# A change to a kernel

A Trainium2 kernel in Tile. Each change is traced through the code before it is run; then its result is given, and at the end why.

## The inputs

From the reference program:

~~~python
D_MODEL = 1024
BATCH = 1
SEQ = 512
DEPTH = 1
DEC_BATCH = 1
DEC_SEQ = 64
PAST_LEN = 128
CHUNK = 64
Q_BLOCK = 128
ROPE_THETA = 10000.0
NORM_EPS = 1e-6
NEG_INF = -1e30
MIX_WIDTH = D_MODEL
DIFF_HEADS = 4
DIFF_HEAD_DIM = 64
DIFF_WIDTH = DIFF_HEADS * 2 * DIFF_HEAD_DIM
MLA_HEADS = 4
MLA_Q_LORA = 256
MLA_KV_LORA = 128
MLA_NOPE = 128
MLA_ROPE = 64
MLA_V = 128
MLA_WIDTH = MLA_HEADS * MLA_V
MLA_SCALE = (MLA_NOPE + MLA_ROPE) ** -0.5
OFF_DQ = 0
OFF_DK = OFF_DQ + DIFF_WIDTH
OFF_DV = OFF_DK + DIFF_WIDTH
OFF_CQ = OFF_DV + DIFF_WIDTH
OFF_CKV = OFF_CQ + MLA_Q_LORA
OFF_KR = OFF_CKV + MLA_KV_LORA
IN_COLS = OFF_KR + MLA_ROPE
D_FF = 2816
CONV_W = 3
kernel_name = "hymba_diff_mla_convffn_stream_step"
_drawn_inputs = setup_inputs
def setup_inputs(seed: int = 0) -> dict:
    key = jax.random.key(seed)
    ks = jax.random.split(key, 32)
    f32 = jnp.float32
    def nrm(k, shape, scale=1.0):
        return jax.random.normal(k, shape, f32) * scale
    def gain(k, shape):
        return 1.0 + 0.05 * jax.random.normal(k, shape, f32)
    return {
        "x_prompt": nrm(ks[0], (BATCH, SEQ, D_MODEL)),
        "x_sample": nrm(ks[1], (DEC_BATCH, DEC_SEQ, D_MODEL)),
        "cache_diff_k": nrm(ks[2], (DEPTH, DEC_BATCH, PAST_LEN, DIFF_HEADS, 2, DIFF_HEAD_DIM)),
        "cache_diff_v": nrm(ks[3], (DEPTH, DEC_BATCH, PAST_LEN, DIFF_HEADS, 2 * DIFF_HEAD_DIM)),
        "cache_mla_ckv": nrm(ks[4], (DEPTH, DEC_BATCH, PAST_LEN, MLA_KV_LORA)),
        "cache_mla_krope": nrm(ks[5], (DEPTH, DEC_BATCH, PAST_LEN, MLA_ROPE)),
        "state_conv": nrm(ks[6], (DEPTH, DEC_BATCH, CONV_W - 1, D_FF)),
        "g_attn": gain(ks[7], (DEPTH, D_MODEL)),
        "w_in": nrm(ks[8], (DEPTH, D_MODEL, IN_COLS), D_MODEL ** -0.5),
        "lambda_q1": nrm(ks[9], (DEPTH, DIFF_HEAD_DIM), 0.1),
        "lambda_k1": nrm(ks[10], (DEPTH, DIFF_HEAD_DIM), 0.1),
        "lambda_q2": nrm(ks[11], (DEPTH, DIFF_HEAD_DIM), 0.1),
        "lambda_k2": nrm(ks[12], (DEPTH, DIFF_HEAD_DIM), 0.1),
        "g_diff_sub": gain(ks[13], (DEPTH, 2 * DIFF_HEAD_DIM)),
        "g_q_lora": gain(ks[14], (DEPTH, MLA_Q_LORA)),
        "w_q_b": nrm(ks[15], (DEPTH, MLA_Q_LORA, MLA_HEADS * (MLA_NOPE + MLA_ROPE)), MLA_Q_LORA ** -0.5),
        "g_kv_lora": gain(ks[16], (DEPTH, MLA_KV_LORA)),
        "w_kv_b": nrm(ks[17], (DEPTH, MLA_KV_LORA, MLA_HEADS * (MLA_NOPE + MLA_V)), MLA_KV_LORA ** -0.5),
        "w_out": nrm(ks[18], (DEPTH, MIX_WIDTH, D_MODEL), MIX_WIDTH ** -0.5),
        "g_ffn": gain(ks[19], (DEPTH, D_MODEL)),
        "w_up": nrm(ks[20], (DEPTH, D_MODEL, 2 * D_FF), D_MODEL ** -0.5),
        "w_conv": nrm(ks[21], (DEPTH, CONV_W, D_FF), CONV_W ** -0.5),
        "b_conv": nrm(ks[22], (DEPTH, D_FF), 0.01),
        "w_down": nrm(ks[23], (DEPTH, D_FF, D_MODEL), D_FF ** -0.5),
        "g_final": gain(ks[24], (D_MODEL,)),
    }
def setup_inputs(seed=0):
    import zlib
    import numpy as np
    out = dict(_drawn_inputs(seed))
    spreads = {}
    factors = {'lambda_q1': 18.539,
     'lambda_k1': 36.357,
     'g_q_lora': 8.0,
     'b_conv': 8.0,
     'lambda_q2': 8.0,
     'lambda_k2': 8.0}
    for name, (base, spread) in spreads.items():
        noise = np.random.default_rng([zlib.crc32(name.encode()), seed]).standard_normal(out[name].shape)
        drawn = base * np.exp(spread * noise) if base else spread * noise
        out[name] = __import__('jax').numpy.asarray(drawn.astype(out[name].dtype))
    for name, factor in factors.items():
        out[name] = (out[name] * factor).astype(out[name].dtype)
    return out
~~~

## The kernel

This version passes the check below.

~~~python
import math
from contextlib import ExitStack
import numpy as np
import concourse.bacc as bacc
import concourse.bass as bass
import concourse.tile as tile
from concourse import mybir
from concourse._compat import with_exitstack
from concourse.bass_utils import run_bass_kernel_spmd
F32 = mybir.dt.float32
F32R = mybir.dt.float32r
AF = mybir.ActivationFunctionType
ALU = mybir.AluOpType
AX = mybir.AxisListType
P = 128
D = 1024
KD = D // P
SEQ = 512
DEC = 64
PAST = 128
T = SEQ + DEC
TK = SEQ + PAST + DEC
HEADS = 4
DFF = 2816
NJ = DFF // P
CHUNK = 64
EPS = 1e-6
NEG = -1e30
LAM0 = 0.8 - 0.6 * math.exp(0.0)
MSCALE = 192.0 ** -0.5
DSCALE = 64.0 ** -0.5
GRP = ((0, 256), (256, 320))
SEGS = (4, 4, 4, 3, 3, 4)
V_GA, V_GF, V_GO = 0, 8, 16
V_GQ, V_GKV, V_GS = 24, 26, 27
V_CW, V_CB, V_ST = 28, 94, 116
V_LAM = 160
V_N = 160 + 256
@with_exitstack
def stream_step(ctx: ExitStack, tc: tile.TileContext, i, o):
    nc = tc.nc
    sb = ctx.enter_context(tc.tile_pool(name="sb", bufs=1))
    ps = ctx.enter_context(tc.tile_pool(name="ps", bufs=1, space=bass.MemoryType.PSUM))
    PS_BUFS = {"acc": 2, "S": 3, "T": 2, "O": 1}
    def psum(tag, name):
        return ps.tile([P, 512], F32, tag=tag, bufs=PS_BUFS[tag], name=name)
    def tmp(name, shape=(P, 580), tag="t", bufs=4, dt=F32):
        return sb.tile(list(shape), dt, tag=tag, bufs=bufs, name=name)
    def small(name, n, tag="sm"):
        return sb.tile([P, n], F32, tag=tag, bufs=16 if tag == "sm" else 8, name=name)
    def tt(out, a, b, op, eng=None):
        (eng or nc.vector).tensor_tensor(out=out, in0=a, in1=b, op=op)
    def stt(out, a, s, b, op0, op1):
        nc.vector.scalar_tensor_tensor(out=out, in0=a, scalar=s, in1=b, op0=op0, op1=op1)
    def split(hi, lo, src, eng=None):
        nc.scalar.copy(out=hi, in_=src)
        tt(lo, src, hi.bitcast(F32), ALU.subtract, eng)
    class Weights:
        def __init__(self, src, n, name):
            self.raw = sb.tile([P, 1024], F32, tag="wraw", bufs=3, name=name + "r")
            nc.sync.dma_start(out=self.raw[:, :n], in_=src)
            self.n = n
            self.name = name
            self.hi = self.lo = None
        def split(self, eng=None):
            n = self.n
            self.hi = sb.tile([P, 1024], F32R, tag="whi", bufs=4, name=self.name + "h")
            self.lo = sb.tile([P, 1024], F32R, tag="wlo", bufs=4, name=self.name + "l")
            split(self.hi[:, :n], self.lo[:, :n], self.raw[:, :n], eng)
            return self
    def mm3(out, w, wcols, x, xcols, k, first, last):
        wh, wl = w.hi[:, wcols], w.lo[:, wcols]
        xh, xl = x[0][k][:, xcols], x[1][k][:, xcols]
        nc.tensor.matmul(out, lhsT=wh, rhs=xh, start=first, stop=False)
        nc.tensor.matmul(out, lhsT=wh, rhs=xl, start=False, stop=False)
        nc.tensor.matmul(out, lhsT=wl, rhs=xh, start=False, stop=last)
    def gemm(out, w, woff, x, ks, xcols, m=P):
        for n, k in enumerate(ks):
            mm3(out, w, slice(woff + n * m, woff + (n + 1) * m), x, xcols, k,
                n == 0, n == len(ks) - 1)
    def quarters(name, dt=F32R):
        tiles = [sb.tile([P, 4, T], dt, tag="X", bufs=4, name=f"{name}{n}") for n in range(2)]
        return [tiles[k // 4][:, k % 4] for k in range(KD)], tiles
    vec = sb.tile([P, V_N], F32, tag="vec", name="vec")
    nc.sync.dma_start(out=vec, in_=i["vec"])
    ident = sb.tile([P, P], F32, tag="ident", name="ident")
    ones = sb.tile([P, P], F32, tag="ones", name="ones")
    mhalf = sb.tile([P, 1], F32, tag="mhalf", name="mhalf")
    nc.vector.memset(ones, 1.0)
    nc.vector.memset(mhalf, -0.5)
    def rsqrt_small(out, ms):
        tt(out, ms, mhalf[:ms.shape[0]].broadcast_to(list(ms.shape)), ALU.pow, nc.gpsimd)
    def norm_cols(sqs, cn, n, tag="acc", out=None):
        nt = (cn + P - 1) // P
        pc = psum(tag, "ncol")
        for t in range(nt):
            w = min(P, cn - t * P)
            for m, sq in enumerate(sqs):
                nc.tensor.matmul(pc[:w, t:t + 1], lhsT=sq[:, t * P:t * P + w], rhs=ones[:, 0:1],
                                 start=(m == 0), stop=(m == len(sqs) - 1))
        return norm_tail(pc, cn, n, out)
    def norm_tail(pc, cn, n, out=None):
        nt = (cn + P - 1) // P
        full = cn // P
        ms = small("ms", nt, "sn")
        if full < nt:
            nc.gpsimd.memset(ms[:, full:nt], 1.0)
            nc.vector.tensor_scalar(out=ms[:cn - full * P, full:nt], in0=pc[:cn - full * P, full:nt],
                                    scalar1=1.0 / n, scalar2=EPS, op0=ALU.mult, op1=ALU.add)
        nc.vector.tensor_scalar(out=ms[:, :full], in0=pc[:, :full], scalar1=1.0 / n, scalar2=EPS,
                                op0=ALU.mult, op1=ALU.add)
        rc = out if out is not None else small("rc", nt, "sn")
        rsqrt_small(rc[:, :nt], ms)
        return rc
    def spread(rc, c0, cn, tag="acc"):
        nt = (cn + P - 1) // P
        diag = tmp("diag", (P, 3, P), tag="ob", bufs=3)
        tt(diag[:, :nt, :], ident.unsqueeze(1).broadcast_to([P, nt, P]),
           rc[:, c0 // P:c0 // P + nt].unsqueeze(2).broadcast_to([P, nt, P]), ALU.mult)
        pb = psum(tag, "rbc")
        nc.tensor.matmul(pb[:, :cn], lhsT=ones, rhs=diag.rearrange("p a b -> p (a b)")[:, :cn],
                         start=True, stop=True)
        return pb
    warm = small("warm", 1)
    nc.scalar.activation(out=warm, in_=ones[:, 0:1], func=AF.Exp)
    (xh, xht), (xl, xlt) = quarters("xh"), quarters("xl")
    X = (xh, xl)
    xraw = sb.tile([P, KD, T], F32, tag="X3", name="xraw")
    w_k = []
    for k in range(KD):
        nc.sync.dma_start(out=xraw[:, k, :], in_=i["xT"][:, k, :])
        if k in (0, 3):
            w_k.append(Weights(i["w_in"][len(w_k)], 1024, f"wk{k}"))
    w_q = [Weights(i["w_in"][2], 1024, "wq0")]
    nc.sync.dma_start(out=ident, in_=i["ident"])
    sqt = sb.tile([P, KD, T], F32, tag="M", bufs=2, name="sqt")
    for k in range(KD):
        g = vec[:, V_GA + k:V_GA + k + 1]
        nc.scalar.activation(out=xh[k], in_=xraw[:, k, :], func=AF.Copy, scale=g)
        stt(xl[k], xraw[:, k, :], g, xh[k].bitcast(F32), ALU.mult, ALU.subtract)
        if k in (0, 3):
            w_k[k // 3].split()
        if k % 2 == 0:
            nc.scalar.activation(out=sqt[:, k, :], in_=xraw[:, k, :], func=AF.Square)
        else:
            tt(sqt[:, k, :], xraw[:, k, :], xraw[:, k, :], ALU.mult, nc.gpsimd)
            tt(sqt[:, k - 1, :], sqt[:, k - 1, :], sqt[:, k, :], ALU.add)
    cs = []
    for name in ("cos", "sin"):
        raw = tmp(name)
        nc.sync.dma_start(out=raw[:, :T], in_=i[name])
        cs.append(raw)
    w_q[0].split()
    w_q.append(Weights(i["w_in"][3], 1024, "wq1").split(nc.gpsimd))
    r_col = sb.tile([P, 5], F32, tag="rcol", name="r_col")
    norm_cols([sqt[:, k, :] for k in range(0, KD, 2)], T, D, "O", r_col)
    r_bc = sb.tile([P, T], F32, tag="r", name="r_bc")
    tabs = [tmp(name + "r", tag="rtab", bufs=2) for name in ("cos", "sin")]
    for c0, cn in GRP:
        pb = spread(r_col, c0, cn, "S")
        for n in range(2):
            tt(tabs[n][:, c0:c0 + cn], cs[n][:, c0:c0 + cn], pb[:, :cn], ALU.mult)
        nc.scalar.copy(out=r_bc[:, c0:c0 + cn], in_=pb[:, :cn])
    lv = vec[:, V_LAM:V_LAM + 256].rearrange("p (a b d) -> p a b d", a=2, b=2)
    lprod = tmp("lprod", (P, 2, 64), tag="rd", bufs=2)
    tt(lprod, lv[:, :, 0, :], lv[:, :, 1, :], ALU.mult)
    lsum = small("lsum", 2)
    nc.vector.tensor_reduce(out=lsum, in_=lprod, axis=AX.X, op=ALU.add)
    lexp = small("lexp", 2)
    nc.scalar.activation(out=lexp, in_=lsum, func=AF.Exp)
    nlam = sb.tile([P, 1], F32, tag="nlam", name="nlam")
    tt(nlam, lexp[:, 1:2], lexp[:, 0:1], ALU.subtract)
    nc.vector.tensor_scalar(out=nlam, in0=nlam, scalar1=-LAM0, scalar2=None, op0=ALU.add)
    gsub = sb.tile([P, 1], F32, tag="gsub", name="gsub")
    nc.vector.tensor_scalar(out=gsub, in0=vec[:, V_GS:V_GS + 1], scalar1=1.0 - LAM0, scalar2=None,
                            op0=ALU.mult)
    qkT = sb.tile([P, HEADS, T + TK], F32, tag="X3", name="qkT")
    qT = qkT[:, :, :T]
    kT = qkT[:, :, T:]
    vd = sb.tile([P, 6, 512], F32, tag="vd", name="vd")
    nc.sync.dma_start(out=kT[:, :, SEQ:SEQ + PAST], in_=i["c_dk"])
    nc.sync.dma_start(out=vd[:, 4, :], in_=i["c_dv"])
    def rope_evac(pa, c0, cn, ctab, stab, scale):
        out = []
        for tab in (ctab, stab):
            pr = tmp("pr", (P, 320), tag="rp", bufs=4)
            if scale is None:
                tt(pr[:, :cn], pa[:, :cn], tab[:, c0:c0 + cn], ALU.mult)
            else:
                stt(pr[:, :cn], pa[:, :cn], scale, tab[:, c0:c0 + cn], ALU.mult, ALU.mult)
            out.append(pr)
        return out
    def rope_pair(ws, x, ks, ctab, stab, stA, stB, scale, tags=("acc", "acc")):
        for g, (c0, cn) in enumerate(GRP):
            prods = []
            for n in range(2):
                acc = psum(tags[g], f"rp{n}")
                gemm(acc[:, :cn], ws[n], 0 if ws[0] is not ws[1] else n * len(ks) * P, x, ks,
                     slice(c0, c0 + cn))
                prods.append(rope_evac(acc, c0, cn, ctab, stab, scale))
            (ac, as_), (bc, bs) = prods
            tt(stA[:, c0:c0 + cn], ac[:, :cn], bs[:, :cn], ALU.subtract)
            tt(stB[:, c0:c0 + cn], bc[:, :cn], as_[:, :cn], ALU.add)
    def qk_pair(ws, pair, is_k, tags=("acc", "acc")):
        st = [tmp(f"st{n}") for n in range(2)]
        rope_pair(ws, X, range(KD), tabs[0], tabs[1], st[0], st[1], None if is_k else DSCALE, tags)
        for n in range(2):
            for hm in range(4):
                h, m = 2 * pair + hm // 2, hm % 2
                rows = slice(64 * m + 32 * n, 64 * m + 32 * n + 32)
                src = st[n][32 * hm:32 * hm + 32, :]
                if is_k:
                    nc.sync.dma_start(out=kT[rows, h, 0:SEQ], in_=src[:, 0:SEQ])
                    nc.sync.dma_start(out=kT[rows, h, SEQ + PAST:TK], in_=src[:, SEQ:T])
                else:
                    nc.sync.dma_start(out=qT[rows, h, :], in_=src[:, :T])
            if is_k:
                nc.sync.dma_start(out=o["kd"][2 * pair + n], in_=st[n][:, :T])
    def load_pair(idx):
        return [Weights(i["w_in"][idx + n], 1024, f"wi{idx + n}").split() for n in range(2)]
    qk_pair(w_k, 0, True, ("acc", "S"))
    qk_pair(w_q, 0, False, ("T", "acc"))
    lat = sb.tile([P, 2 * (2 * T + TK)], F32R, tag="M", bufs=2, name="lat")
    cq = lat[:, :4 * T].rearrange("p (s k t) -> p s k t", s=2, k=2)
    ckv = lat[:, 4 * T:].rearrange("p (s t) -> p s t", s=2)
    CQ = tuple([cq[:, n, k] for k in range(2)] for n in range(2))
    def latent(ws, n, gcol, outs, store):
        raws = []
        for w in ws:
            c = tmp("lc")
            for c0, cn in GRP:
                acc = psum("acc", "lacc")
                gemm(acc[:, :cn], w, 0, X, range(KD), slice(c0, c0 + cn))
                tt(c[:, c0:c0 + cn], acc[:, :cn], r_bc[:, c0:c0 + cn], ALU.mult)
            raws.append(c)
        for c0, cn in GRP:
            sqs = []
            for m, c in enumerate(raws):
                sq = tmp("lsq", (P, 320), tag="rp", bufs=4)
                nc.scalar.activation(out=sq[:, :cn], in_=c[:, c0:c0 + cn], func=AF.Square)
                sqs.append(sq)
            pb = spread(norm_cols(sqs, cn, n, "O"), 0, cn, "O")
            for m, c in enumerate(raws):
                stt(c[:, c0:c0 + cn], c[:, c0:c0 + cn], vec[:, gcol + m:gcol + m + 1], pb[:, :cn],
                    ALU.mult, ALU.mult)
        for m, c in enumerate(raws):
            for hi, lo, src in outs(m, c):
                split(hi, lo, src)
            if store is not None:
                nc.sync.dma_start(out=store, in_=c[:, :T])
    latent([Weights(i["w_in"][8 + n], 1024, f"wcq{n}").split() for n in range(2)], 256, V_GQ,
           lambda m, c: [(cq[:, 0, m, :], cq[:, 1, m, :], c[:, :T])], None)
    latent([Weights(i["w_in"][10], 1024, "wckv").split()], 128, V_GKV,
           lambda m, c: [(ckv[:, 0, 0:SEQ], ckv[:, 1, 0:SEQ], c[:, 0:SEQ]),
                         (ckv[:, 0, SEQ + PAST:TK], ckv[:, 1, SEQ + PAST:TK], c[:, SEQ:T])], o["ckv"])
    cc = tmp("cc", (P, P), tag="rd", bufs=2)
    nc.sync.dma_start(out=cc, in_=i["c_ckv"])
    split(ckv[:, 0, SEQ:SEQ + PAST], ckv[:, 1, SEQ:SEQ + PAST], cc)
    wv = [Weights(i["w_v"][n], 1024, f"wv{n}").split() for n in range(4)]
    xs = sb.tile([P, KD, P], F32R, tag="xs", name="xs")
    for n in range(2):
        nc.vector.tensor_copy(out=xs[:, 4 * n:4 * n + 4, 0:DEC], in_=xht[n][:, :, SEQ:T])
        nc.vector.tensor_copy(out=xs[:, 4 * n:4 * n + 4, DEC:P], in_=xlt[n][:, :, SEQ:T])
    for t in range(5):
        acc = psum("acc", "pv")
        for k in range(KD):
            wh = wv[k // 2].hi[:, (k % 2) * 512:(k % 2) * 512 + 512]
            wl = wv[k // 2].lo[:, (k % 2) * 512:(k % 2) * 512 + 512]
            a = xs[:, k, :] if t == 4 else xh[k][:, t * P:(t + 1) * P]
            nc.tensor.matmul(acc, lhsT=a, rhs=wh, start=(k == 0), stop=False)
            nc.tensor.matmul(acc, lhsT=a, rhs=wl, start=False, stop=(t == 4 and k == KD - 1))
            if t < 4:
                nc.tensor.matmul(acc, lhsT=xl[k][:, t * P:(t + 1) * P], rhs=wh, start=False,
                                 stop=(k == KD - 1))
        if t < 4:
            nc.scalar.activation(out=vd[:, t, :], in_=acc, func=AF.Copy, scale=r_col[:, t:t + 1])
        else:
            dst = vd[:DEC, 5, :]
            nc.scalar.copy(out=dst, in_=acc[DEC:P])
            tt(dst, dst, acc[:DEC], ALU.add)
            nc.scalar.activation(out=dst, in_=dst, func=AF.Copy, scale=r_col[:DEC, 4:5])
    nc.sync.dma_start(out=o["vp"], in_=vd[:, 0:4, :])
    nc.sync.dma_start(out=o["vs"], in_=vd[:DEC, 5, :])
    mixd = sb.tile([P, 2, HEADS, T], F32R, tag="M", bufs=2, name="mixd")
    def softmax(S, np_, nk, b, name):
        if b is not None:
            nc.vector.memset(S[0:64, nk - 64:nk], NEG)
        nmax = small("nmax", 1)
        nc.vector.tensor_reduce(out=nmax[:np_], in_=S[:np_, :nk], axis=AX.X, op=ALU.max, negate=True)
        p = sb.tile([P, 512], F32, tag="P", bufs=4, name=name)
        s = small("s", 1)
        nc.scalar.activation(out=p[:np_, :nk], in_=S[:np_, :nk], func=AF.Exp, bias=nmax[:np_],
                             accum_out=s[:np_])
        rs = small("rs", 1)
        nc.vector.reciprocal(out=rs[:np_], in_=s[:np_])
        return p, rs
    def transposed(a, nk, name):
        pt_ps = psum("T", "tp")
        pt = sb.tile([P, 512], F32, tag="PT", bufs=3, name=name)
        nb = (nk + P - 1) // P
        for n in range(nb):
            w = min(P, nk - n * P)
            nc.tensor.transpose(out=pt_ps[:w, n * P:n * P + P], in_=a[:, n * P:n * P + w],
                                identity=ident)
        full = nk // P * P
        nc.scalar.copy(out=pt[:, :full], in_=pt_ps[:, :full])
        if full < nk:
            nc.scalar.copy(out=pt[:nk - full, full:full + P], in_=pt_ps[:nk - full, full:full + P])
        return pt
    def diff_probs(score, nk, b):
        pr = []
        for m in range(2):
            S = psum("S", f"S{m}")
            score(S, m)
            pr.append(softmax(S, P, nk, b, f"p{m}"))
        (p0, r0), (p1, r1) = pr
        c1 = small("c1", 1)
        tt(c1, r1, nlam, ALU.mult)
        nc.vector.tensor_scalar(out=p0[:, :nk], in0=p0[:, :nk], scalar1=r0, scalar2=None, op0=ALU.mult)
        stt(p0[:, :nk], p1[:, :nk], c1, p0[:, :nk], ALU.mult, ALU.add)
        return transposed(p0, nk, "aT")
    def diff_block(h, b):
        nk = P * (b + 1)
        def score(S, m):
            nc.tensor.matmul(S[:, :nk], lhsT=qT[64 * m:64 * m + 64, h, b * P:(b + 1) * P],
                             rhs=kT[64 * m:64 * m + 64, h, 0:nk], start=True, stop=True)
        return diff_probs(score, nk, b)
    def diff_sample(pair):
        nk = PAST + DEC
        def score(S, m):
            for e in range(2):
                h = 2 * pair + e
                nc.tensor.matmul(S[64 * e:64 * e + 64, :nk], lhsT=qT[64 * m:64 * m + 64, h, SEQ:T],
                                 rhs=kT[64 * m:64 * m + 64, h, SEQ:TK], start=True, stop=True)
        return diff_probs(score, nk, None)
    def av_block(O, ocols, v, h, b, pt):
        for n in range(b + 1):
            nc.tensor.matmul(O[:, ocols], lhsT=v[:, n, h * P:(h + 1) * P], rhs=pt[:, n * P:(n + 1) * P],
                             start=(n == 0), stop=(n == b))
    def av_sample(O, ocols, v, h, pt):
        e = h % 2
        nc.tensor.matmul(O[:, ocols], lhsT=v[:, 4, h * P:(h + 1) * P], rhs=pt[:, 64 * e:64 * e + 64],
                         start=True, stop=False)
        nc.tensor.matmul(O[:, ocols], lhsT=v[:DEC, 5, h * P:(h + 1) * P],
                         rhs=pt[:DEC, P + 64 * e:P + 64 * e + 64], start=False, stop=True)
    def diff_norm(O, n, store):
        width = n * P
        ss = small("oss", n)
        for c in range(n):
            sq = tmp("osq", (P, P), tag="rd", bufs=2)
            nc.scalar.activation(out=sq, in_=O[:, c * P:(c + 1) * P], func=AF.Square,
                                 accum_out=ss[:, c:c + 1])
        ms = small("oms", n)
        nc.vector.tensor_scalar(out=ms, in0=ss, scalar1=1.0 / P, scalar2=EPS, op0=ALU.mult, op1=ALU.add)
        rn = small("orn", n)
        rsqrt_small(rn, ms)
        ob = sb.tile([P, 512], F32, tag="PT", bufs=3, name="ob")
        tt(ob[:, :width].rearrange("p (a b) -> p a b", b=P), O[:, :width].rearrange("p (a b) -> p a b", b=P),
           rn.unsqueeze(2).broadcast_to([P, n, P]), ALU.mult)
        ot = psum("T", "ot")
        for c in range(n):
            nc.tensor.transpose(out=ot[:, c * P:(c + 1) * P], in_=ob[:, c * P:(c + 1) * P], identity=ident)
        for hi, lo, cols in store:
            nc.scalar.activation(out=hi, in_=ot[:, cols], func=AF.Copy, scale=gsub)
            stt(lo, ot[:, cols], gsub, hi.bitcast(F32), ALU.mult, ALU.subtract)
    def av_tokens(O, orow, ocols, pts, n):
        for m, (lhsT, rhs) in enumerate(pts):
            nc.tensor.matmul(O[orow, ocols], lhsT=lhsT, rhs=rhs, start=(m == 0), stop=(m == n - 1))
    def diff_head(h):
        O = psum("O", "O")
        hc = slice(h * P, (h + 1) * P)
        for b in range(4):
            pt = diff_block(h, b)
            av_tokens(O, slice(0, P), slice(b * P, b * P + P),
                      [(pt[:, n * P:(n + 1) * P], vd[:, n, hc]) for n in range(b + 1)], b + 1)
        diff_norm(O, 4, [(mixd[:, 0, h, 0:SEQ], mixd[:, 1, h, 0:SEQ], slice(0, SEQ))])
    def diff_pair(pair):
        diff_head(2 * pair)
        diff_head(2 * pair + 1)
        pt = diff_sample(pair)
        O = psum("O", "Os")
        for e in range(2):
            h = 2 * pair + e
            hc = slice(h * P, (h + 1) * P)
            av_tokens(O, slice(64 * e, 64 * e + 64), slice(0, P),
                      [(pt[:, 64 * e:64 * e + 64], vd[:, 4, hc]),
                       (pt[:DEC, P + 64 * e:P + 64 * e + 64], vd[:DEC, 5, hc])], 2)
        diff_norm(O, 1, [(mixd[:, 0, 2 * pair + e, SEQ:T], mixd[:, 1, 2 * pair + e, SEQ:T],
                          slice(64 * e, 64 * e + 64)) for e in range(2)])
    diff_pair(0)
    qk_pair(load_pair(4), 1, True)
    qk_pair(load_pair(6), 1, False)
    wkr = Weights(i["w_kr"], 512, "wkr").split()
    krr = tmp("krr")
    for c0, cn in GRP:
        acc = psum("acc", "kracc")
        gemm(acc[:DEC, :cn], wkr, 0, X, range(KD), slice(c0, c0 + cn), m=DEC)
        nc.scalar.copy(out=krr[:DEC, c0:c0 + cn], in_=acc[:DEC, :cn])
    qn = sb.tile([P, HEADS, T], F32, tag="X", bufs=4, name="qn")
    qr = sb.tile([P, HEADS * T], F32R, tag="X", bufs=4, name="qr")
    qrp = qr[:, :HEADS * SEQ].rearrange("p (h t) -> p h t", h=HEADS)
    qrs = qr[:, HEADS * SEQ:]
    kr = sb.tile([P, 2, TK], F32R, tag="X", bufs=4, name="kr")
    knp = sb.tile([P, HEADS, SEQ], F32, tag="X", bufs=4, name="knp")
    kns = sb.tile([P, HEADS, PAST + DEC], F32, tag="kns", name="kns")
    krs = tmp("krs")
    nc.sync.dma_start(out=krs[0:32, :T], in_=krr[32:64, :T])
    nc.sync.dma_start(out=krs[32:64, :T], in_=krr[0:32, :T])
    ck, sk = tabs[0], tabs[1]
    kro = tmp("kro")
    tt(kro[:DEC, :T], krr[:DEC, :T], ck[:DEC, :T], ALU.mult)
    tt(krs[:DEC, :T], krs[:DEC, :T], sk[:DEC, :T], ALU.mult)
    tt(kro[0:32, :T], kro[0:32, :T], krs[0:32, :T], ALU.subtract)
    tt(kro[32:64, :T], kro[32:64, :T], krs[32:64, :T], ALU.add)
    nc.sync.dma_start(out=o["kr"], in_=kro[:DEC, :T])
    krd = tmp("krd", (P, TK), tag="krd", bufs=1)
    for e in range(2):
        rows = slice(64 * e, 64 * e + 64)
        nc.sync.dma_start(out=krd[rows, 0:SEQ], in_=kro[:DEC, 0:SEQ])
        nc.sync.dma_start(out=krd[rows, SEQ + PAST:TK], in_=kro[:DEC, SEQ:T])
        nc.sync.dma_start(out=krd[rows, SEQ:SEQ + PAST], in_=i["c_kr"])
    nc.scalar.copy(out=kr[:, 0, :], in_=krd)
    tt(kr[:DEC, 1, :], krd[:DEC], kr.bitcast(F32)[:DEC, 0, :], ALU.subtract)
    diff_pair(1)
    mtab = []
    for name in ("cos", "sin"):
        raw = tmp(name)
        nc.sync.dma_start(out=raw[:, :T], in_=i[name])
        mtab.append(raw)
    wr = Weights(i["w_qb"][:, 1024:], 512, "wqr").split()
    st = [tmp(f"qst{n}") for n in range(2)]
    rope_pair([wr, wr], CQ, range(2), mtab[0], mtab[1], st[0], st[1], MSCALE)
    for h in range(HEADS):
        qd = tmp("qd")
        for e in range(4):
            nc.sync.dma_start(out=qd[32 * e:32 * e + 32, :T], in_=st[e % 2][32 * h:32 * h + 32, :T])
        for dst, src in ((qrp[:, h, :], qd[:, :SEQ]), (qrs[:, h * DEC:(h + 1) * DEC], qd[:, SEQ:T])):
            nc.scalar.copy(out=dst, in_=src)
            tt(dst[DEC:P], src[DEC:P], dst.bitcast(F32)[DEC:P], ALU.subtract)
    wn = Weights(i["w_qb"][:, 0:1024], 1024, "wqn").split()
    for h in range(HEADS):
        for c0, cn in GRP:
            acc = psum("acc", "qnacc")
            gemm(acc[:, :cn], wn, h * 256, CQ, range(2), slice(c0, c0 + cn))
            nc.scalar.activation(out=qn[:, h, c0:c0 + cn], in_=acc[:, :cn], func=AF.Copy, scale=MSCALE)
    wkv = Weights(i["w_kvb"], 1024, "wkv").split()
    CK = ([ckv[:, 0]], [ckv[:, 1]])
    for h in range(HEADS):
        for c0, cn, dst in ((0, 256, knp), (256, 256, knp), (SEQ, PAST + DEC, kns)):
            acc = psum("acc", "knacc")
            gemm(acc[:, :cn], wkv, h * P, CK, range(1), slice(c0, c0 + cn))
            nc.scalar.copy(out=dst[:, h, c0 % SEQ:c0 % SEQ + cn], in_=acc[:, :cn])
    vm = sb.tile([P, 6, 512], F32, tag="vd", name="vm")
    for t in range(6):
        m = P if t < 5 else DEC
        a, b = ckv[:, 0, t * P:t * P + m], ckv[:, 1, t * P:t * P + m]
        acc = psum("acc", "vmacc")
        nc.tensor.matmul(acc[:m], lhsT=a, rhs=wkv.hi[:, 512:], start=True, stop=False)
        nc.tensor.matmul(acc[:m], lhsT=a, rhs=wkv.lo[:, 512:], start=False, stop=False)
        nc.tensor.matmul(acc[:m], lhsT=b, rhs=wkv.hi[:, 512:], start=False, stop=True)
        nc.scalar.copy(out=vm[:m, t, :], in_=acc[:m])
    mixm = sb.tile([P, 2, HEADS, T], F32R, tag="M", bufs=2, name="mixm")
    def mla_scores(S, h, b):
        nk = P * (b + 1)
        q = slice(b * P, b * P + P)
        nc.tensor.matmul(S[:, :nk], lhsT=qn[:, h, q], rhs=knp[:, h, :nk], start=True, stop=False)
        nc.tensor.matmul(S[:, :nk], lhsT=qrp[:, h, q], rhs=kr[:, 0, :nk], start=False, stop=False)
        nc.tensor.matmul(S[:, :nk], lhsT=qrp[:DEC, h, q], rhs=kr[:DEC, 1, :nk], start=False, stop=True)
    def mla_sample_scores(S, h):
        nk = PAST + DEC
        nc.tensor.matmul(S[:, :nk], lhsT=qrs[:, h * DEC:h * DEC + P], rhs=kr[:, 0, SEQ:TK], start=True, stop=False)
        nc.tensor.matmul(S[:, :nk], lhsT=qrs[:DEC, h * DEC:h * DEC + P], rhs=kr[:DEC, 1, SEQ:TK],
                         start=False, stop=False)
        for e in range(2):
            nc.tensor.matmul(S[64 * e:64 * e + 64, :nk], lhsT=qn[:, h + e, SEQ:T], rhs=kns[:, h + e, :],
                             start=False, stop=True)
    def mla_probs(S, nk, b):
        p, rs = softmax(S, P, nk, b, "pm")
        nc.vector.tensor_scalar(out=p[:, :nk], in0=p[:, :nk], scalar1=rs, scalar2=None, op0=ALU.mult)
        return transposed(p, nk, "pT")
    def mla_group(grp):
        c0, cn = GRP[grp]
        sampleT = None
        for h in range(HEADS):
            O = psum("O", "Om")
            for n, b in enumerate((2 * grp, 2 * grp + 1)):
                nk = P * (b + 1)
                S = psum("S", "Sm")
                mla_scores(S, h, b)
                av_block(O, slice(n * P, n * P + P), vm, h, b, mla_probs(S, nk, b))
            if grp == 1:
                if h % 2 == 0:
                    S = psum("S", "Sms")
                    mla_sample_scores(S, h)
                    sampleT = mla_probs(S, PAST + DEC, None)
                av_sample(O, slice(256, 320), vm, h, sampleT)
            ob = tmp("omb", (P, 320), tag="ob", bufs=3)
            nc.scalar.copy(out=ob[:, :cn], in_=O[:, :cn])
            split(mixm[:, 0, h, c0:c0 + cn], mixm[:, 1, h, c0:c0 + cn], ob[:, :cn])
    mla_group(0)
    mla_group(1)
    x1 = sb.tile([P, KD, T], F32, tag="X3", name="x1")
    nc.sync.dma_start(out=x1, in_=i["xT"])
    H2 = (quarters("h2h")[0], quarters("h2l")[0])
    def out_gemm(w, half, seg, x, ks, grp, f, tag="acc"):
        c0, cn = GRP[grp]
        acc = psum(tag, "yacc")
        gemm(acc[:, :cn], w, half, x, ks, slice(c0, c0 + cn))
        dst = x1[:, f, c0:c0 + cn]
        tt(dst, dst, acc[:, :cn], ALU.add)
    class Norm:
        def __init__(self, grp, name):
            self.c0, self.cn = GRP[grp]
            self.acc = tmp(name, (P, 320), tag="rtab", bufs=2)
            self.n = 0
        def add(self, f):
            src = x1[:, f, self.c0:self.c0 + self.cn]
            acc = self.acc[:, :self.cn]
            if self.n == 0:
                nc.scalar.activation(out=acc, in_=src, func=AF.Square)
            else:
                sq = tmp("nsq", (P, 320), tag="rd", bufs=2)
                nc.scalar.activation(out=sq[:, :self.cn], in_=src, func=AF.Square)
                tt(acc, acc, sq[:, :self.cn], ALU.add, nc.vector if f == 7 else nc.gpsimd)
            self.n += 1
        def finish(self):
            return spread(norm_cols([self.acc], self.cn, D, "O"), 0, self.cn, "O")
    MD = tuple([mixd[:, n, k] for k in range(HEADS)] for n in range(2))
    MM = tuple([mixm[:, n, k] for k in range(HEADS)] for n in range(2))
    for fp in range(4):
        w = Weights(i["w_out"][0, fp], 1024, f"wo{fp}").split()
        for e in range(2):
            for grp in range(2):
                out_gemm(w, e * 512, 0, MD, range(4), grp, 2 * fp + e)
    wo = [Weights(i["w_out"][1, fp], 1024, f"wp{fp}").split() for fp in range(4)]
    for grp in range(2):
        c0, cn = GRP[grp]
        nrm = Norm(grp, f"n2{grp}")
        for f in range(8):
            out_gemm(wo[f // 2], (f % 2) * 512, 1, MM, range(4), grp, f, ("T", "S")[grp])
            nrm.add(f)
        rn = nrm.finish()
        for k in range(KD):
            t = tmp("h2t", (P, 320), tag="rp", bufs=4)
            stt(t[:, :cn], x1[:, k, c0:c0 + cn], vec[:, V_GF + k:V_GF + k + 1], rn[:, :cn],
                ALU.mult, ALU.mult)
            split(H2[0][k][:, c0:c0 + cn], H2[1][k][:, c0:c0 + cn], t[:, :cn])
    cst = sb.tile([P, NJ, 4], F32, tag="cst", name="cst")
    zero = sb.tile([P, 2], F32, tag="zero", name="zero")
    nc.vector.memset(zero, 0.0)
    UP_TAGS = ("acc", "S")
    def up(j, act, slot):
        wg = Weights(i["w_up"][NJ + j], 1024, f"wg{j}").split()
        wu = Weights(i["w_up"][j], 1024, f"wu{j}").split()
        G = tmp("G", tag="rtab", bufs=2)
        nc.gpsimd.tensor_copy(out=G[:, 0:2], in_=zero)
        nc.gpsimd.tensor_copy(out=G[:, 514:516], in_=vec[:, V_ST + 2 * j:V_ST + 2 * j + 2])
        us = []
        for n, (c0, cn) in enumerate(GRP):
            acc = psum(("acc", "S")[n], "gacc")
            gemm(acc[:, :cn], wg, 0, H2, range(KD), slice(c0, c0 + cn))
            if n == 0:
                nc.scalar.copy(out=G[:, 2:258], in_=acc[:, :256])
            else:
                nc.scalar.copy(out=G[:, 258:514], in_=acc[:, :256])
                nc.scalar.copy(out=G[:, 516:580], in_=acc[:, 256:320])
        for n, (c0, cn) in enumerate(GRP):
            acc = psum(("acc", "S")[n], "uacc")
            gemm(acc[:, :cn], wu, 0, H2, range(KD), slice(c0, c0 + cn))
            us.append(acc)
        nc.gpsimd.tensor_copy(out=cst[:, j, 0:2], in_=G[:, 512:514])
        nc.gpsimd.tensor_copy(out=cst[:, j, 2:4], in_=G[:, 578:580])
        cw = [vec[:, V_CW + 3 * j + n:V_CW + 3 * j + n + 1] for n in range(3)]
        cb = vec[:, V_CB + j:V_CB + j + 1]
        c = tmp("conv", tag="t", bufs=4)
        nc.vector.tensor_scalar(out=c[:, :578], in0=G[:, 0:578], scalar1=cw[0], scalar2=cb,
                                op0=ALU.mult, op1=ALU.add)
        stt(c[:, :578], G[:, 1:579], cw[1], c[:, :578], ALU.mult, ALU.add)
        stt(c[:, :578], G[:, 2:580], cw[2], c[:, :578], ALU.mult, ALU.add)
        a = tmp("silu", tag="t", bufs=4)
        nc.scalar.activation(out=a[:, :578], in_=c[:, :578], func=AF.Silu)
        tt(c[:, 0:256], a[:, 0:256], us[0][:, :256], ALU.mult)
        tt(c[:, 256:512], a[:, 256:512], us[1][:, :256], ALU.mult)
        tt(c[:, 512:576], a[:, 514:578], us[1][:, 256:320], ALU.mult)
        split(act[:, 0, slot, :], act[:, 1, slot, :], c[:, :T])
    def down_w(s, base, fp):
        n = SEGS[s]
        return Weights(i[f"w_dn{s}"][fp], 2 * n * P, f"wd{s}{fp}").split()
    def down(s, act, last):
        n = SEGS[s]
        A = tuple([act[:, m, k] for k in range(n)] for m in range(2))
        if not last:
            for fp in range(4):
                w = down_w(s, 0, fp)
                for e in range(2):
                    for grp in range(2):
                        out_gemm(w, e * n * P, 2, A, range(n), grp, 2 * fp + e, tag="T")
            return
        ws = [down_w(s, 0, fp) for fp in range(4)]
        for grp in range(2):
            c0, cn = GRP[grp]
            nrm = Norm(grp, f"nf{grp}")
            for f in range(8):
                out_gemm(ws[f // 2], (f % 2) * n * P, 2, A, range(n), grp, f, tag=("acc", "S")[grp])
                nrm.add(f)
            rn = nrm.finish()
            for f in range(8):
                y = x1[:, f, c0:c0 + cn]
                stt(y, y, vec[:, V_GO + f:V_GO + f + 1], rn[:, :cn], ALU.mult, ALU.mult)
                nc.sync.dma_start(out=o["y"][f, :, c0:c0 + cn], in_=y)
    acts = []
    j = 0
    for s, n in enumerate(SEGS):
        act = sb.tile([P, 2, n, T], F32R, tag="M", bufs=2, name=f"act{s}")
        acts.append(act)
        for slot in range(n):
            up(j, act, slot)
            j += 1
        if s > 0:
            down(s - 1, acts[s - 1], False)
    nc.sync.dma_start(out=o["conv"], in_=cst)
    down(len(SEGS) - 1, acts[-1], True)
def _tables():
    inv = (np.float32(10000.0) ** (-np.arange(32, dtype=np.float32) * np.float32(2.0 / 64))).astype(np.float32)
    pos = np.concatenate([np.arange(SEQ), PAST + np.arange(DEC)]).astype(np.float32)
    ang = (pos[:, None] * inv[None, :]).astype(np.float32).astype(np.float64)
    cos = np.tile(np.cos(ang).T, (4, 1))
    sin = np.tile(np.sin(ang).T, (4, 1))
    f = lambda a: np.ascontiguousarray(a.astype(np.float32))
    return f(cos), f(sin)
def _ktiles(w):
    k, n = w.shape
    return np.ascontiguousarray(w.reshape(k // P, P, n).transpose(1, 0, 2)).reshape(P, -1)
def _layout(a):
    a = {k: np.asarray(v) for k, v in a.items()}
    d = {}
    x = np.concatenate([a["x_prompt"][0], a["x_sample"][0]], 0)
    d["xT"] = np.ascontiguousarray(x.T.reshape(KD, P, T).transpose(1, 0, 2))
    w_in = a["w_in"][0]
    tiles = []
    for pair in range(2):
        for off in (512, 0):
            for half in range(2):
                cols = np.concatenate([off + (4 * pair + hm) * 64 + 32 * half + np.arange(32)
                                       for hm in range(4)])
                tiles.append(w_in[:, cols])
    tiles += [w_in[:, 1536:1664], w_in[:, 1664:1792], w_in[:, 1792:1920]]
    d["w_in"] = np.stack([_ktiles(t) for t in tiles])
    d["w_kr"] = _ktiles(w_in[:, 1920:1984])
    wv = _ktiles(w_in[:, 1024:1536]).reshape(P, 4, 1024)
    d["w_v"] = np.ascontiguousarray(wv.transpose(1, 0, 2))
    wq = a["w_q_b"][0].reshape(256, 4, 192)
    nope = [_ktiles(wq[:, h, :128]) for h in range(4)]
    rope = [_ktiles(wq[:, :, 128 + 32 * n:160 + 32 * n].reshape(256, 128)) for n in range(2)]
    d["w_qb"] = np.ascontiguousarray(np.concatenate(nope + rope, 1))
    wk = a["w_kv_b"][0].reshape(128, 4, 256)
    d["w_kvb"] = np.ascontiguousarray(np.concatenate([wk[:, :, :128].reshape(128, 512),
                                                      wk[:, :, 128:].reshape(128, 512)], 1))
    wo = a["w_out"][0].reshape(2, 4, P, 4, 2, P)
    d["w_out"] = np.ascontiguousarray(wo.transpose(0, 3, 2, 4, 1, 5)).reshape(2, 4, P, 1024)
    wu = a["w_up"][0].reshape(KD, P, 2 * NJ, P)
    d["w_up"] = np.ascontiguousarray(wu.transpose(2, 1, 0, 3)).reshape(2 * NJ, P, 1024)
    wd = a["w_down"][0].reshape(NJ, P, 4, 2, P)
    j = 0
    for s, n in enumerate(SEGS):
        d[f"w_dn{s}"] = np.ascontiguousarray(wd[j:j + n].transpose(2, 1, 3, 0, 4)).reshape(4, P, 2 * n * P)
        j += n
    d["c_dk"] = np.ascontiguousarray(a["cache_diff_k"][0, 0].transpose(2, 3, 1, 0)).reshape(P, 4, PAST)
    d["c_dv"] = np.ascontiguousarray(a["cache_diff_v"][0, 0]).reshape(PAST, 512)
    d["c_ckv"] = np.ascontiguousarray(a["cache_mla_ckv"][0, 0].T)
    d["c_kr"] = np.ascontiguousarray(a["cache_mla_krope"][0, 0].T)
    fm = lambda v: v.reshape(-1, P).T
    lam = np.concatenate([a["lambda_q1"][0], a["lambda_k1"][0], a["lambda_q2"][0], a["lambda_k2"][0]])
    d["vec"] = np.ascontiguousarray(np.concatenate([
        fm(a["g_attn"][0]), fm(a["g_ffn"][0]), fm(a["g_final"]), fm(a["g_q_lora"][0]),
        fm(a["g_kv_lora"][0]), fm(a["g_diff_sub"][0]),
        a["w_conv"][0].reshape(3, NJ, P).transpose(2, 1, 0).reshape(P, -1),
        fm(a["b_conv"][0]),
        a["state_conv"][0, 0].reshape(2, NJ, P).transpose(2, 1, 0).reshape(P, -1),
        np.tile(lam[None], (P, 1))], 1))
    d["cos"], d["sin"] = _tables()
    d["ident"] = np.eye(P, dtype=np.float32)
    return d
_OUTS = {"kd": (4, P, T), "vp": (P, 4, 512), "vs": (DEC, 512), "ckv": (P, T), "kr": (DEC, T),
         "conv": (P, NJ, 4), "y": (KD, P, T)}
def kernel(**inputs):
    arrays = {"in_" + k: v for k, v in _layout(inputs).items()}
    nc = bacc.Bacc("TRN2", target_bir_lowering=False, num_devices=1)
    ins = {k[3:]: nc.dram_tensor(k, v.shape, mybir.dt.from_np(v.dtype), kind="ExternalInput").ap()
           for k, v in arrays.items()}
    outs = {k: nc.dram_tensor("out_" + k, s, F32, kind="ExternalOutput").ap() for k, s in _OUTS.items()}
    with tile.TileContext(nc) as tc:
        stream_step(tc, ins, outs)
    r = run_bass_kernel_spmd(nc, [arrays], core_ids=[0])
    g = {k: np.asarray(r.results[0]["out_" + k]) for k in _OUTS}
    y = g["y"].reshape(D, T).T
    kd = g["kd"].reshape(2, 2, 4, 32, T).transpose(4, 0, 2, 1, 3).reshape(T, 4, 2, 64)
    vp = g["vp"].transpose(1, 0, 2).reshape(SEQ, 4, 128)
    vs = g["vs"].reshape(DEC, 4, 128)
    ckv = g["ckv"].T
    kr = g["kr"].T
    conv = g["conv"].transpose(2, 1, 0).reshape(4, DFF)
    c = np.ascontiguousarray
    return (c(y[None, :SEQ]), c(y[None, SEQ:]),
            c(kd[None, None, :SEQ]), c(vp[None, None]), c(ckv[None, None, :SEQ]), c(kr[None, None, :SEQ]),
            c(conv[None, None, :2]),
            c(kd[None, None, SEQ:]), c(vs[None, None]), c(ckv[None, None, SEQ:]), c(kr[None, None, SEQ:]),
            c(conv[None, None, 2:]))
~~~

## The check

Each version is built for the chip and then run in the instruction-level simulator with its race detector on. The run must end, and the outputs must be finite and agree with the reference within bounds. A version can fail by a data race, a semaphore race, a deadlock, NaN or inf, wrong values, a read of memory that it has not written, or a refusal by the build. The simulator fills memory that was never written with NaN and refuses most reads of bytes that still belong to an earlier tile. Tile gives a tile its slot at its first write; tiles of one tag take their slots in the order in which the code first writes them, while other ready work may be reordered; a deadlock over slots is found when the kernel is built.

## Change 1, to the kernel above

~~~diff
--- before.py
+++ after.py
@@ -282,18 +282,20 @@
     nc.sync.dma_start(out=o["vp"], in_=vd[:, 0:4, :])
     nc.sync.dma_start(out=o["vs"], in_=vd[:DEC, 5, :])
     mixd = sb.tile([P, 2, HEADS, T], F32R, tag="M", bufs=2, name="mixd")
-    def softmax(S, np_, nk, b, name):
-        if b is not None:
-            nc.vector.memset(S[0:64, nk - 64:nk], NEG)
-        nmax = small("nmax", 1)
-        nc.vector.tensor_reduce(out=nmax[:np_], in_=S[:np_, :nk], axis=AX.X, op=ALU.max, negate=True)
-        p = sb.tile([P, 512], F32, tag="P", bufs=4, name=name)
-        s = small("s", 1)
-        nc.scalar.activation(out=p[:np_, :nk], in_=S[:np_, :nk], func=AF.Exp, bias=nmax[:np_],
-                             accum_out=s[:np_])
-        rs = small("rs", 1)
-        nc.vector.reciprocal(out=rs[:np_], in_=s[:np_])
-        return p, rs
+    def softmax(S, nk, masked, sums, name):
+        m = sums.shape[1]
+        Sv = S[:, :m * nk].rearrange("p (m k) -> p m k", m=m)
+        if masked:
+            nc.vector.memset(Sv[0:64, :, nk - 64:nk], NEG)
+        nmax = small("nmax", 2)
+        nc.vector.tensor_reduce(out=nmax[:, :m], in_=Sv, axis=AX.X, op=ALU.max, negate=True)
+        ps_ = []
+        for n in range(m):
+            p = sb.tile([P, 512], F32, tag="P", bufs=4, name=name)
+            nc.scalar.activation(out=p[:, :nk], in_=Sv[:, n], func=AF.Exp, bias=nmax[:, n:n + 1],
+                                 accum_out=sums[:, n:n + 1])
+            ps_.append(p)
+        return ps_
     def transposed(a, nk, name):
         pt_ps = psum("T", "tp")
         pt = sb.tile([P, 512], F32, tag="PT", bufs=3, name=name)
@@ -307,32 +309,38 @@
         if full < nk:
             nc.scalar.copy(out=pt[:nk - full, full:full + P], in_=pt_ps[:nk - full, full:full + P])
         return pt
-    def diff_probs(score, nk, b):
-        pr = []
-        for m in range(2):
-            S = psum("S", f"S{m}")
-            score(S, m)
-            pr.append(softmax(S, P, nk, b, f"p{m}"))
-        (p0, r0), (p1, r1) = pr
-        c1 = small("c1", 1)
-        tt(c1, r1, nlam, ALU.mult)
-        nc.vector.tensor_scalar(out=p0[:, :nk], in0=p0[:, :nk], scalar1=r0, scalar2=None, op0=ALU.mult)
-        stt(p0[:, :nk], p1[:, :nk], c1, p0[:, :nk], ALU.mult, ALU.add)
+    def diff_probs(score, nk, masked, sums):
+        if nk <= 256:
+            S = psum("S", "S")
+            for m in range(2):
+                score(S[:, m * nk:(m + 1) * nk], m)
+            p0, p1 = softmax(S, nk, masked, sums, "p")
+        else:
+            pr = []
+            for m in range(2):
+                S = psum("S", "S")
+                score(S[:, :nk], m)
+                pr += softmax(S, nk, masked, sums[:, m:m + 1], "p")
+            p0, p1 = pr
+        c1 = small("c1", 2)
+        nc.vector.reciprocal(out=c1[:, 0:1], in_=sums[:, 1:2])
+        stt(c1[:, 1:2], sums[:, 0:1], nlam, c1[:, 0:1], ALU.mult, ALU.mult)
+        stt(p0[:, :nk], p1[:, :nk], c1[:, 1:2], p0[:, :nk], ALU.mult, ALU.add)
         return transposed(p0, nk, "aT")
-    def diff_block(h, b):
+    def diff_block(h, b, sums):
         nk = P * (b + 1)
         def score(S, m):
-            nc.tensor.matmul(S[:, :nk], lhsT=qT[64 * m:64 * m + 64, h, b * P:(b + 1) * P],
+            nc.tensor.matmul(S, lhsT=qT[64 * m:64 * m + 64, h, b * P:(b + 1) * P],
                              rhs=kT[64 * m:64 * m + 64, h, 0:nk], start=True, stop=True)
-        return diff_probs(score, nk, b)
-    def diff_sample(pair):
+        return diff_probs(score, nk, True, sums)
+    def diff_sample(pair, sums):
         nk = PAST + DEC
         def score(S, m):
             for e in range(2):
                 h = 2 * pair + e
-                nc.tensor.matmul(S[64 * e:64 * e + 64, :nk], lhsT=qT[64 * m:64 * m + 64, h, SEQ:T],
+                nc.tensor.matmul(S[64 * e:64 * e + 64], lhsT=qT[64 * m:64 * m + 64, h, SEQ:T],
                                  rhs=kT[64 * m:64 * m + 64, h, SEQ:TK], start=True, stop=True)
-        return diff_probs(score, nk, None)
+        return diff_probs(score, nk, False, sums)
     def av_block(O, ocols, v, h, b, pt):
         for n in range(b + 1):
             nc.tensor.matmul(O[:, ocols], lhsT=v[:, n, h * P:(h + 1) * P], rhs=pt[:, n * P:(n + 1) * P],
@@ -343,7 +351,7 @@
                          start=True, stop=False)
         nc.tensor.matmul(O[:, ocols], lhsT=v[:DEC, 5, h * P:(h + 1) * P],
                          rhs=pt[:DEC, P + 64 * e:P + 64 * e + 64], start=False, stop=True)
-    def diff_norm(O, n, store):
+    def diff_norm(O, n, sums, store):
         width = n * P
         ss = small("oss", n)
         for c in range(n):
@@ -351,7 +359,9 @@
             nc.scalar.activation(out=sq, in_=O[:, c * P:(c + 1) * P], func=AF.Square,
                                  accum_out=ss[:, c:c + 1])
         ms = small("oms", n)
-        nc.vector.tensor_scalar(out=ms, in0=ss, scalar1=1.0 / P, scalar2=EPS, op0=ALU.mult, op1=ALU.add)
+        s0 = sums[:, :, 0]
+        stt(ms, s0, EPS, s0, ALU.mult, ALU.mult)
+        stt(ms, ss, 1.0 / P, ms, ALU.mult, ALU.add)
         rn = small("orn", n)
         rsqrt_small(rn, ms)
         ob = sb.tile([P, 512], F32, tag="PT", bufs=3, name="ob")
@@ -369,15 +379,17 @@
     def diff_head(h):
         O = psum("O", "O")
         hc = slice(h * P, (h + 1) * P)
+        sums = sb.tile([P, 4, 2], F32, tag="sums", bufs=3, name="sums")
         for b in range(4):
-            pt = diff_block(h, b)
+            pt = diff_block(h, b, sums[:, b])
             av_tokens(O, slice(0, P), slice(b * P, b * P + P),
                       [(pt[:, n * P:(n + 1) * P], vd[:, n, hc]) for n in range(b + 1)], b + 1)
-        diff_norm(O, 4, [(mixd[:, 0, h, 0:SEQ], mixd[:, 1, h, 0:SEQ], slice(0, SEQ))])
+        diff_norm(O, 4, sums, [(mixd[:, 0, h, 0:SEQ], mixd[:, 1, h, 0:SEQ], slice(0, SEQ))])
     def diff_pair(pair):
         diff_head(2 * pair)
         diff_head(2 * pair + 1)
-        pt = diff_sample(pair)
+        sums = sb.tile([P, 1, 2], F32, tag="sums", bufs=3, name="ssums")
+        pt = diff_sample(pair, sums[:, 0])
         O = psum("O", "Os")
         for e in range(2):
             h = 2 * pair + e
@@ -385,7 +397,7 @@
             av_tokens(O, slice(64 * e, 64 * e + 64), slice(0, P),
                       [(pt[:, 64 * e:64 * e + 64], vd[:, 4, hc]),
                        (pt[:DEC, P + 64 * e:P + 64 * e + 64], vd[:DEC, 5, hc])], 2)
-        diff_norm(O, 1, [(mixd[:, 0, 2 * pair + e, SEQ:T], mixd[:, 1, 2 * pair + e, SEQ:T],
+        diff_norm(O, 1, sums, [(mixd[:, 0, 2 * pair + e, SEQ:T], mixd[:, 1, 2 * pair + e, SEQ:T],
                           slice(64 * e, 64 * e + 64)) for e in range(2)])
     diff_pair(0)
     qk_pair(load_pair(4), 1, True)
@@ -459,6 +471,7 @@
         nc.tensor.matmul(acc[:m], lhsT=a, rhs=wkv.lo[:, 512:], start=False, stop=False)
         nc.tensor.matmul(acc[:m], lhsT=b, rhs=wkv.hi[:, 512:], start=False, stop=True)
         nc.scalar.copy(out=vm[:m, t, :], in_=acc[:m])
+    SCALE_ENG = nc.gpsimd
     mixm = sb.tile([P, 2, HEADS, T], F32R, tag="M", bufs=2, name="mixm")
     def mla_scores(S, h, b):
         nk = P * (b + 1)
@@ -475,8 +488,12 @@
             nc.tensor.matmul(S[64 * e:64 * e + 64, :nk], lhsT=qn[:, h + e, SEQ:T], rhs=kns[:, h + e, :],
                              start=False, stop=True)
     def mla_probs(S, nk, b):
-        p, rs = softmax(S, P, nk, b, "pm")
-        nc.vector.tensor_scalar(out=p[:, :nk], in0=p[:, :nk], scalar1=rs, scalar2=None, op0=ALU.mult)
+        sums = small("msum", 1)
+        p, = softmax(S, nk, b is not None, sums, "p")
+        rs = small("mrs", 1)
+        nc.vector.reciprocal(out=rs, in_=sums)
+        SCALE_ENG.tensor_scalar(out=p[:, :nk], in0=p[:, :nk], scalar1=rs, scalar2=1.0, op0=ALU.mult,
+                                op1=ALU.mult)
         return transposed(p, nk, "pT")
     def mla_group(grp):
         c0, cn = GRP[grp]
~~~

### Trace

1. The hunks in order.
- `softmax`: takes `sums`, views S as `[P, m, nk]`, uses one memset and one reduce for m score blocks, and writes row sums through `accum_out=sums[:, n:n+1]`. The reciprocal leaves it.
- `diff_probs`: for `nk <= 256` one PSUM tile of tag S holds both maps; otherwise there are two tiles. The scaling of p0 goes, and c1 becomes two columns.
- `diff_block`, `diff_sample`: the matmuls write the slice passed in.
- `diff_norm`: EPS is multiplied by s0 squared.
- `diff_head`, `diff_pair`: new tag `sums`, 3 slots of at most 32 bytes.
- `mla_probs`: new `msum` and `mrs`, and the scaling moves to `SCALE_ENG = nc.gpsimd`.

2. Shapes. For b=0, nk=128, m=2, and `S[:, :256]` becomes `[P,2,128]`. For b=1, nk=256 and 512 columns are one full bank. The sample has nk=192 and 384 columns. For b=2 and b=3, `sums[:, m:m+1]` has shape `[P,1]`, so m=1, with nk=384 and 512. `sums[:, b]` of `[P,4,2]` is `[P,2]`. Every view stays in 512 fp32, so no matmul crosses a bank. The returned lists have two, one plus one, and one elements, which fit `p0, p1 =`, `pr +=` and `p, =`.

3. The mask. `Sv[0:64, :, nk - 64:nk]` at b=0 writes columns 64:128 and 192:256, the last 64 of each map. At b=1 it writes 192:256 and 448:512. At b=3 it is 448:512 of a single map. The sample passes `False`, as None did before. The reduce over X yields `[P,m]`, matching `nmax[:, :m]`, and each exp takes its own column as bias. The mask is intact.

4. Algebra. c1[:,1] is s0·nlam/s1, so p0 becomes e0 + s0·nlam·e1/s1, which is s0 times the old value. Hence O is s0 times the old O. The new `ms` is EPS·s0² + ss/P = s0²·(old ms), and its power of -0.5 removes s0. In the sample, token rows 64e:64e+64 of O line up with the same rows of S and therefore of `sums`. The values agree algebraically. The fp32 range is a further question: s0 lies between 1 and nk, so ss grows by at most 512². The drawn lambda factors are large, but the printed lines give no number for nlam, so overflow can be neither shown nor excluded.

5. Is every byte of `sums` written before `diff_norm` reads column 0? For b=0,1 both columns are written by n=0,1; for b=2,3 by m=0,1. All eight are written. `ssums` has one row of two. `c1[:, 0:1]` is written by the reciprocal before the stt reads it, and Tile tracks that dependency. Three slots of tag `sums` serve at most the heads in flight, and each tile's last read, in its `diff_norm`, needs no later `sums` tile. No slot cycle appears.

6. The largest tags of `sb` in bytes per partition: vec 1664, ident and ones 1024, t 9344, X 36864, X3 20480 (`qkT`), M 36864, wraw 12288, whi and wlo 32768, vd 12288, r 2304, rtab 4672, rp 5120, ob 4608, rd 2560, krd 2816, kns 3072, xs 4096, P 8192, PT 6144, cst 352. These add to 207520. The small tags at 32 bytes a slot give 24·32 = 768 and the five single ones 160, so 208448. Three slots of `sums` add 96, giving 208544 against about 208 KiB. There is room.

7. GpSimd operands: `SCALE_ENG.tensor_scalar` reads and writes `p`, an SBUF tile, with `rs` in SBUF. No PSUM is involved. The scalar is a `[P,1]` fp32 column and the second factor is 1.0. Partition ownership is per core and Tile supplies waits from the ScalarE writer and to the TensorE transpose. This is legal.

8. Now the shared S tile. At b=0 `score(S[:, 0:128], 0)` issues a matmul with `lhsT=qT[0:64, ...]`, `rhs=kT[0:64, ...]`, start=True. Directly after it `score(S[:, 128:256], 1)` uses `lhsT=qT[64:128, ...]`. Does the second start=True destroy the first map? It clears the has_written bits of the bank, not data, and neither group accumulates further. The first map's values survive that.

9. May the two matmuls run at once? The first has its 64 contraction rows at partition 0, the second at partition 64: row tiles with disjoint row groups. The Trainium skill's TensorE page says such tiles overlap, with starts about 4 ns apart, and no data dependency joins the two. Both outputs cover partitions 0 to 127 of one bank. The Trainium skill's PSUM page says different row tiles may not access one bank at the same time, that software must keep them apart, and that two such writes into one bank × quadrant raise PSUM_COLLISION from four fp32 columns up. Here there are 128 columns each.

10. Does anything separate them? Between the two calls of `score` stands no reader; `softmax` comes after both. Tile gives two TensorE instructions in one bank only queue order, which is sufficient except across row tiles. Matmuls start and complete in program order, but the second can begin before the first has drained, so queue order does not close this. Before the change each m called `psum("S", f"S{m}")`, and two live tiles have different banks.

11. Extent: h=0, b=0 is the first trip and already has the pair. b=1 has it with 256 columns each. b=2 takes the else branch with separate tiles and is clean. In `diff_sample` the order is m=0 e=0, m=0 e=1, m=1 e=0, m=1 e=1. Within one m only the column tile differs, which is allowed; between e=0 of m=0 and e=0 of m=1 the row tile differs on the same quadrants, 0 and 1. The MLA matmuls with `[:DEC]` follow full 128-row ones that share rows 0:63, and their code is unaltered.

12. Weighing. Algebra, mask, space, `sums` coverage and the GpSimd scaling close; the fp32 range stays open without a number. The remaining fault is the pair of row tiles in one bank, met first at `diff_head(0)`, b=0. It follows from the printed lines. The doubt is whether the detector treats two TensorE writes as a bank conflict, since their bytes are disjoint. The forecast is a PSUM bank conflict; if that is not reported, the version should pass.

Verdict before the run: it fails with a data race (chance of passing: 32 in 100).

### Result

The version failed with a data race.

~~~text
PsumBankConflict: PSUM bank conflict (core 0): PE WRITE(S_892) and the earlier PE WRITE(S_892) both use PSUM bank 3, partitions 0-31, and nothing orders them: the earlier instruction is PE instruction #490 and engine PE is only synchronized with PE instructions through #449. PSUM collision: two Tensor Engine matmuls from different row tiles (stationary operands at SBUF partitions 0 and 64, tiling mode 64x128) write the same PSUM bank quadrant (partitions 0-127 and 0-127) without ordering. The PE array runs different row tiles of one tiling mode concurrently; on trn2 this is NRT error 1004 (PSUM_COLLISION) at 4 or more fp32 columns per matmul and silently wrong sums at 1-2 columns.
Prior Instruction I-893 :  PE Matmult wait:S[DMAHW1_49]>=64 out=[dt.float32@S_892_set:[[512, 128], [1, 128]]] in=[dt.float32@qkT_196_set+576:[[5120, 64], [1, 128]], dt.float32@qkT_196_set:[[5120, 64], [1, 128]]] start_tensor_calc=True stop_tensor_calc=True tile_size=(64, 128) tile_position=(0, 0)  update:S[PE_49]++1
Current Instruction I-894 :  PE Matmult wait:S[DMAHW0_49]>=112 out=[dt.float32@S_892_set+128:[[512, 128], [1, 128]]] in=[dt.float32@qkT_196_set+328256:[[5120, 64], [1, 128]], dt.float32@qkT_196_set+327680:[[5120, 64], [1, 128]]] start_tensor_calc=True stop_tensor_calc=True tile_size=(64, 128) tile_position=(64, 0)  update:S[PE_49]++1
~~~

## Trying a fix

Steps 9 and 10 found this fault. I-893 and I-894 write columns 0:128 and 128:256 of S_892 from SBUF partitions 0 and 64; PE #490 is unordered, since synchronization reaches #449. The second matmul must wait for the first, or take another bank.

~~~diff
--- before.py
+++ after.py
@@ -311,9 +311,10 @@
         return pt
     def diff_probs(score, nk, masked, sums):
-        if nk <= 256:
+        if masked and nk <= 256:
             S = psum("S", "S")
             for m in range(2):
                 score(S[:, m * nk:(m + 1) * nk], m)
-            p0, p1 = softmax(S, nk, masked, sums, "p")
+                nc.vector.memset(S[0:64, (m + 1) * nk - 64:(m + 1) * nk], NEG)
+            p0, p1 = softmax(S, nk, False, sums, "p")
         else:
             pr = []
~~~

Map 0's mask now stands between the two row tiles: VectorE waits for the first matmul, and Tile's same-bank ordering makes the second wait for VectorE. The shared tile and single reduce stay. The unmasked sample takes the branch with separate tiles, within the existing three S slots. The risks are that the cross-engine wait is not emitted for disjoint columns, and that the unresolved range of nlam hides a numerical fault. Chance of passing: 83 in 100.

The patched version passed the check.

The run confirms the patched version in the simulator only; it was not run on a chip. The patch cures the fault: at `nk` 128 and 256, map 0's memset waits for the first matmul and the second waits for that memset. It gives up that overlap, the single memset over both maps, and the shared tile and reduce in `diff_sample`, whose row tiles the same patch separates.

## Why change 1 failed

The Trainium skill's PSUM page decides the case: different row tiles may not access one bank quadrant at once, disjoint columns included, and software must order them. Before the change, `psum("S", f"S{m}")` gave each map its own tile, so two live maps had different banks and a reused slot waited for its readers.

A chip would be harmed. With 128 columns per matmul, that page gives `PSUM_COLLISION`, error 1004. The chip case itself was not run.

The trace in hindsight. The forecast was right. Steps 8 to 10 decided it, and they hold. The byte sum of step 6 recounts to 208544. The message settles step 12's doubt: the detector does report two TensorE writes with disjoint columns. Step 4's open fp32 range is settled for these inputs, since the patched version keeps the s0-scaled algebra and passed. Step 7's GpSimd scaling, not shown by the failing run, ran to the end in the patched version, which keeps `SCALE_ENG = nc.gpsimd`. The sample pair of step 11 was never reported by a run; the patched version gives each map its own tile there.

To carry over. When a change packs outputs of separate matmuls into one PSUM tile, compare the start partitions of their stationary operands: matmuls of one tiling mode on different row groups, such as 64-row matmuls at partitions 0 and 64, are different row tiles, and neither disjoint columns nor queue order makes one shared bank quadrant safe. Give each its own bank, or make the later one wait for the earlier.
